# A change to a kernel

A Trainium2 kernel in raw Bass. Each change is traced through the code before it is run; then its result is given, and at the end why.

## The inputs

From the reference program:

~~~python
D_MODEL = 1024
BATCH = 1
SEQ = 256
DEPTH = 2
GRID_W = 64
CTX_LEN = 256
LN_EPS = 1e-5
D_CONV = 512
CONV_WIDTH = 31
N_Q_HEADS = 8
N_KV_HEADS = 2
HEAD_DIM = 64
WINDOW = 128
BLOCK = 128
ROPE_BASE = 10000.0
D_ATTN = N_Q_HEADS * HEAD_DIM
D_KV = N_KV_HEADS * HEAD_DIM
N_MLSTM_HEADS = 4
MLSTM_HEAD_DIM = 128
D_MLSTM = N_MLSTM_HEADS * MLSTM_HEAD_DIM
CHUNK = 64
N_GATE_COLS = 2 * 2 * N_MLSTM_HEADS
N_BRANCHES = 3
IN_SPLITS = (2 * D_CONV, D_ATTN, D_KV, D_KV, D_MLSTM, D_MLSTM, D_MLSTM, D_MLSTM, N_GATE_COLS, N_BRANCHES * D_MODEL)
D_IN = 2 * D_CONV + D_ATTN + 2 * D_KV + 4 * D_MLSTM + N_GATE_COLS + N_BRANCHES * D_MODEL
N_EXPERTS = 16
N_GROUPS = 4
EXPERTS_PER_GROUP = N_EXPERTS // N_GROUPS
TOP_K = 2
D_EXPERT = 512
kernel_name = "hybrid_conv_swa_mlstm_moe_dit"
_drawn_inputs = setup_inputs
def setup_inputs(seed: int = 0) -> dict:
    key = jax.random.key(seed)
    ks = iter(jax.random.split(key, 40))
    f32 = jnp.float32
    def nrm(shape, scale):
        return jax.random.normal(next(ks), shape, f32) * scale
    D = D_MODEL
    beta = (8.0 * DEPTH) ** -0.25
    f_bias = jnp.linspace(3.0, 6.0, N_MLSTM_HEADS, dtype=f32)
    ig_b = nrm((DEPTH, 2, N_MLSTM_HEADS), 0.1)
    fg_b = f_bias + nrm((DEPTH, 2, N_MLSTM_HEADS), 0.1)
    return {
        "x": nrm((BATCH, SEQ, D), 1.0),
        "c": nrm((BATCH, D), 1.0),
        "ctx": nrm((BATCH, CTX_LEN, D), 1.0),
        "c_ctx": nrm((D,), 1.0),
        "ln_in_g": 1.0 + nrm((D,), 0.02),
        "ln_in_b": nrm((D,), 0.02),
        "w_router": nrm((D, N_EXPERTS), D ** -0.5),
        "b_router": nrm((N_EXPERTS,), 0.01),
        "w_mod": nrm((DEPTH, D, 6 * D), D ** -0.5),
        "b_mod": nrm((DEPTH, 6 * D), 0.02),
        "w_in": nrm((DEPTH, D, D_IN), D ** -0.5),
        "conv_w": nrm((DEPTH, CONV_WIDTH, D_CONV), CONV_WIDTH ** -0.5),
        "conv_b": nrm((DEPTH, D_CONV), 0.02),
        "conv_ln_g": 1.0 + nrm((DEPTH, D_CONV), 0.02),
        "conv_ln_b": nrm((DEPTH, D_CONV), 0.02),
        "w_a_out": nrm((DEPTH, D_CONV, D), D_CONV ** -0.5),
        "attn_sink": nrm((DEPTH, N_Q_HEADS), 0.5),
        "w_b_out": nrm((DEPTH, D_ATTN, D), D_ATTN ** -0.5),
        "mlstm_gate_b": jnp.stack([ig_b, fg_b], axis=2),
        "mlstm_norm_g": 1.0 + nrm((DEPTH, D_MLSTM), 0.02),
        "w_c_out": nrm((DEPTH, D_MLSTM, D), D_MLSTM ** -0.5),
        "w_out": nrm((DEPTH, D, D), beta * D ** -0.5),
        "ln1_g": 1.0 + nrm((DEPTH, D), 0.02),
        "ln1_b": nrm((DEPTH, D), 0.02),
        "moe_w_gu": nrm((DEPTH, N_EXPERTS, D, 2 * D_EXPERT), D ** -0.5),
        "moe_w_dn": nrm((DEPTH, N_EXPERTS, D_EXPERT, D), beta * D_EXPERT ** -0.5),
        "ln2_g": 1.0 + nrm((DEPTH, D), 0.02),
        "ln2_b": nrm((DEPTH, D), 0.02),
    }
def setup_inputs(seed=0):
    import zlib
    import numpy as np
    out = dict(_drawn_inputs(seed))
    spreads = {}
    factors = {'conv_b': 6.042,
     'conv_ln_g': 7.382,
     'conv_ln_b': 8.0,
     'attn_sink': 22.82,
     'mlstm_norm_g': 7.351}
    for name, (base, spread) in spreads.items():
        noise = np.random.default_rng([zlib.crc32(name.encode()), seed]).standard_normal(out[name].shape)
        drawn = base * np.exp(spread * noise) if base else spread * noise
        out[name] = __import__('jax').numpy.asarray(drawn.astype(out[name].dtype))
    for name, factor in factors.items():
        out[name] = (out[name] * factor).astype(out[name].dtype)
    return out
~~~

## The kernel

This version passes the check below. Parts that the changes do not touch are left out, as marked.

~~~python
from contextlib import ExitStack
import numpy as np
import concourse.bass as bass
from concourse import mybir
F32 = mybir.dt.float32
ALU = mybir.AluOpType
ACT = mybir.ActivationFunctionType
AX_X = mybir.AxisListType.X
P = 128
D = 1024
KD = D // P
DEPTH = 2
S_LAT, S_CTX = 256, 256
T = S_LAT + S_CTX
TT = T // P
D_CONV, TAPS = 512, 31
PAD = TAPS // 2
CT = D_CONV // P
# ... lines 19 to 21 left out
NE, NG, EPG, DE, TOP_K = 16, 4, 4, 512, 2
# ... lines 23 to 26 left out
K_SCALE = MH ** -0.5
# ... lines 28 to 30 left out
BANKS = 8
ROTATED = 7
MOD_BANK = 7
CAP = P // 4
QUAD = P // CAP
NX = KD + FT
MAX_BLOCKS = 48
# ... lines 38 to 41 left out
SH1, SC1, G1, SH2, SC2, G2 = 0, 8, 16, 24, 32, 40
N_MOD = 6 * KD
# ... lines 44 to 113 left out
def psum_order():
    order = [("c",), ("prep",)]
    order += [("tr1", 0, 0, k) for k in range(KD // 2)]
    order += [("tr1", 0, 1, k) for k in range(2)] + [("modt", 0)]
    for l in range(DEPTH):
        nt = token_tiles(l)
# ... lines 120 to 155 left out
        for h in range(nt // 2):
            order += [("tr2", l, h, k) for k in range(KD // 2)]
            order += [("nat", l, 0, c) for c in range(2)] if h else []
# ... lines 159 to 168 stand in the diff
        if b is None:
            b, turn = turn % ROTATED, turn + 1
        place[key] = (b, uses[b])
        uses[b] += 1
    return order, place
# ... lines 174 to 180 stand in the diff
    rows = [np.stack([token + 1, 2 * token + c + 1, 0 * token], 2).reshape(P, 3 * TT) for c in range(2)]
    return np.concatenate([blocks_from, places, *rows, p // CAP - QUAD, block_row], 1).astype(np.float32)
def host_constants():
    nf = DH // 4
    inv = ROPE_BASE ** (-np.arange(nf, dtype=np.float32) / np.float32(nf))
    pos = np.arange(S_LAT)
    row, col = pos // GRID_W, pos % GRID_W
    d = np.arange(P) % DH
    ang = np.where((d < DH // 2)[:, None], row[None, :], col[None, :]).astype(np.float32) * inv[d % nf][:, None]
    second = (d % (2 * nf)) >= nf
    cos, sin = np.cos(ang), np.where(second[:, None], np.sin(ang), -np.sin(ang))
    partner = np.arange(P) + np.where(second, -nf, nf)
    perm = np.zeros((P, P), np.float32)
# ... lines 194 to 209 left out
def build(nc, a, out):
    order, place = psum_order()
    with ExitStack() as ctx:
        def sb(name, shape):
            return ctx.enter_context(nc.sbuf_tensor(name, shape, F32))
        H = sb("H", [P, TT, D])
# ... lines 216 to 218 left out
        upad = sb("upad", [P, CT, 2, S_LAT + 2 * PAD])
        convT = sb("convT", [P, CT, T])
        qkT = sb("qkT", [P, 6, T])
        v_tok = sb("v_tok", [P, TT, NKV * DH])
        mqk = sb("mqk", [P, 8, T])
# ... lines 224 to 228 left out
        ident = sb("ident", [P, P])
        perm = sb("perm", [P, P])
        before = sb("before", [P, P])
# ... lines 232 to 279 left out
        y_row = ctx.enter_context(nc.sbuf_tensor("y_row", [P, MAX_BLOCKS], mybir.dt.uint32))
        expert_id = ctx.enter_context(nc.sbuf_tensor("expert_id", [1, MAX_BLOCKS], mybir.dt.int32))
        blocks_to = ctx.enter_context(nc.sbuf_tensor("blocks_to", [1, NE], mybir.dt.int32))
        n_blocks = [blocks(l) for l in range(DEPTH)]
        n_quads = [block_quads(l) for l in range(DEPTH)]
        us = nc.dram_tensor("us", [T, D], F32).ap()
        ys = nc.dram_tensor("ys", [T * TOP_K * QUAD, D // QUAD], F32).ap()
# ... lines 287 to 297 left out
        y_tok = [buf.rearrange("p a b -> p (a b)")[:, u * 2 * D:(u + 1) * 2 * D] for buf in (arena[:, :, :], yab[:, :, :])
# ... lines 299 to 308 left out
        o += 2 * TT * (MAX_BLOCKS + 1)
        in_block = routing[:, o:o + 2 * TT * MAX_BLOCKS].rearrange("p (c t b) -> p c t b", c=2, t=TT)
        o += 2 * TT * MAX_BLOCKS
# ... lines 312 to 317 left out
        table = routing[:, o:o + 3 * MAX_BLOCKS]
        o += 3 * MAX_BLOCKS
        no_row = routing[:, o:o + MAX_BLOCKS]
        o += MAX_BLOCKS
# ... lines 322 to 338 stand in the diff
        hT_blk = v_tok[:, 0:2, :]
        staging = [buf[:, 2 * x:2 * x + 2, :].rearrange("p a b -> p (a b)") for buf in (yab, uT, arena) for x in range(4)]
        ln_rows = mo_tok[:, :, :, :].rearrange("p a b c -> p (a b c)")
        ln_g, ln_b = ln_rows[:, 0:D], ln_rows[:, D:2 * D]
        def ln_rows_of(w):
            return (ln_g, ln_b) if w % 2 == 0 else g_rows
        g_rows = [qkT[:, 4:6, :].rearrange("p a b -> p (a b)"),
                  upad[:, :, :, :].rearrange("p a b c -> p (a b c)")[:, 0:D]]
        tri_buf = upad[:, :, :, :].rearrange("p a b c -> p (a b c)")[:, 0:2 * TT * P]\
            .rearrange("p (u s t) -> p u s t", u=2, s=TT)
        r_cover = convT[0:1, 0:2, :].rearrange("p a b -> p (a b)")[:, 0:MAX_BLOCKS * NE].rearrange("p (b e) -> p b e", e=NE)
        mod_rows = upad[:, :, :, :].rearrange("p a b c -> p (a b c)")[:, 2 * TT * P:2 * TT * P + 512]
        router_rows = upad[:, :, :, :].rearrange("p a b c -> p (a b c)")[:, 2 * TT * P:2 * TT * P + T]
# ... lines 352 to 355 left out
        psum = [ctx.enter_context(nc.psum_tensor(f"psum{b}", [P, 512], F32)) for b in range(BANKS)]
        def sem(name):
            return ctx.enter_context(nc.semaphore(name))
# ... lines 359 to 366 left out
        rows_used = sem("ln_rows_used")
# ... lines 368 to 386 left out
        G_BANK, D_BANK, H_BANK, X_BANK = (0, 1), (2, 3), (4, 5), (6, 7)
        quads_ready = [sem(f"quad_transposes_ready{i}") for i in range(2)]
        quads_drained = [sem(f"quad_transposes_drained{i}") for i in range(2)]
        up_drained = sem("block_up_drained")
        silu_ready = sem("block_silu_ready")
        hidT_ready, hidT_drained = sem("block_hidden_transposed"), sem("block_hidden_drained")
        down_drained = sem("block_down_drained")
# ... lines 394 to 398 left out
        us_stored = [sem(f"token_rows_stored{t}") for t in range(TT)]
        route_row_loaded, routed = sem("routing_constants_loaded"), sem("slot_rows_ready")
# ... lines 401 to 406 stand in the diff
            return psum[place[key][0]]
        def wait_ready(eng, *key):
# ... lines 409 to 412 left out
        def wait_drained(eng, *key):
            eng.wait_ge(drained[place[key][0]], place[key][1] + 1)
        def ready_of(*key):
            return ready[place[key][0]]
        def drained_of(*key):
# ... lines 418 to 423 stand in the diff
            return sum((n + 1 - u) // 2 for n in n_blocks[:l])
        win = [a["w_in"][l].rearrange("(k p) n -> p k n", p=P) for l in range(DEPTH)]
# ... lines 426 to 522 left out
        def _(sp):
            def load(key):
# ... lines 525 to 527 left out
                if kind == "mod":
                    u, half = key[2:]
# ... lines 530 to 539 left out
                elif kind == "kk":
# ... lines 541 to 543 left out
                    for dst, src in copies[2:4]:
                        sp.dma_start(dst, src).then_inc(k_copy_loaded, 16)
# ... lines 546 to 560 left out
                for dst, src in pairs:
                    sp.dma_start(dst, src).then_inc(loaded[s], 16)
            def load_when_free(key):
                n = index[key]
                if key == ("a", 1, 0):
                    for t in range(2):
                        sp.wait_ge(gathered[t], 16)
# ... lines 568 to 579 left out
            def load_expert(l):
                parts = expert_parts(l)
                for x in range(NX):
# ... lines 583 to 585 left out
                    sp.dma_start(ring[:, n % NS, (x % 2) * D:(x % 2 + 1) * D], parts[x][0]).then_inc(w_loaded[x], 16)
                nt = token_tiles(l)
                for e in range(1, NE):
                    for x in range(4 if e == 1 else 0, NX):
# ... lines 590 to 593 left out
                        elif x == 8:
                            sp.wait_ge(quads_ready[1], quad_base[l] + 1)
# ... lines 596 to 598 left out
            for dst, src in first_small:
                sp.dma_start(dst, src).then_inc(c_rows_loaded, 16)
# ... lines 601 to 613 left out
            for t in range(2):
                sp.wait_ge(h_ready, sum(NORM_TILES) - 1 + t)
                sp.dma_start(out[0, t * P:(t + 1) * P, :], H[:, t, :]).then_inc(out_sent, 16)
# ... lines 617 to 622 left out
        def _(pool):
            def load_norm_rows(w):
                pool.wait_ge(rows_used, w)
# ... lines 626 to 628 left out
            def dispatch_and_collect(l):
                nt, nb, nquad = token_tiles(l), n_blocks[l], n_quads[l]
# ... lines 631 to 637 left out
                def gather_quad(p):
                    if p >= 3:
                        pool.wait_ge(quads_ready[1], quad_base[l] + p - 1)
                    pool.indirect_dma_start(x_blk[:, p % 2, :], None, us, bass.IndirectOffsetOnAxis(x_row[:, p:p + 1], 0),
                                            bounds_check=T - 1, oob_is_err=False)\
                        .then_inc(quad_loaded[p % 2], 16)
                pool.wait_ge(routed, 2 * l + 1)
# ... lines 645 to 655 stand in the diff
                    if b >= 2:
                        pool.wait_ge(hidT_ready, base + b - 1)
                    nc.gpsimd.tensor_tensor(hid_blk[:, u, :], gated_blk[:, u, :], silu_blk[:, u, :], ALU.mult)\
                        .then_inc(up_drained, 1)
                hidden(0)
                for b in range(nb):
                    if b + 1 < nb:
# ... lines 663 to 675 stand in the diff
                               a[name].rearrange("b (t p) d -> p (b t) d", p=P)).then_inc(x_loaded[tile], 16)
            wait_ready(pool, "gate", 0, 0)
# ... lines 678 to 680 left out
            for dst, src in setup:
                pool.dma_start(dst, src).then_inc(setup_loaded, 16)
            for l in range(DEPTH):
# ... lines 684 to 693 left out
                pool.dma_start(route_row, a["k_route"]).then_inc(route_row_loaded, 16)
# ... lines 695 to 705 left out
        def _(pe):
            def mm(dst, lhsT, rhs, start=True, stop=True):
                return nc.tensor.matmul(dst, lhsT, rhs, start=start, stop=stop)
# ... lines 709 to 726 left out
            for l in range(DEPTH):
                nt = token_tiles(l)
                n = nt * P
                def modulation(x):
                    if x is None:
                        return
                    m, u, half = x
# ... lines 734 to 751 left out
                def transposes(which, h, first=0, last_k=KD // 2):
                    pe.wait_ge(h_ready, 2 * (norm_halves(2 * l + which) + h + 1))
# ... lines 754 to 817 left out
                for c in range(4):
                    wait_slot(pe, "mqk", l, c)
# ... lines 820 to 896 left out
                wait_bank(pe, "cols", l)
                for i in range(8):
                    src = grow[0:64, 5 if i < 4 else 6, (i % 4) * P:(i % 4 + 1) * P]
                    last = nc.tensor.transpose(bank("cols", l)[:, i * 64:(i + 1) * 64], src, ident[0:64, 0:64])
                done(last, "cols", l)
                for t in range(8):
                    wait_drained(pe, "mqk", l, t)
# ... lines 904 to 906 left out
                for i in range(len(UNITS) + 2):
# ... lines 908 to 913 left out
                    if 0 <= i - 2 < len(UNITS):
# ... lines 915 to 917 left out
                        for half in range(nt // 2):
                            wait_bank(pe, "hv", l, m, half)
# ... lines 920 to 951 left out
                for j in range(KD):
                    cols = (j % 2) * P
# ... lines 954 to 968 left out
                def gate_rows(which, first):
                    for g in gate_groups(l):
                        wait_drained(pe, "modt", g)
                    for c in range(nt):
                        key = ("g1" if which == 0 else "g2", l, c)
                        wait_bank(pe, *key)
                        for j in range(4):
                            last = mm(bank(*key)[:, j * P:(j + 1) * P],
                                      modT[:, l, first + 4 * (c % 2) + j, c // 2:c // 2 + 1].broadcast_to([P, P]),
                                      ident[:, :])
                        done(last, *key)
# ... lines 980 to 999 left out
                for h in range(nt // 2):
# ... lines 1001 to 1005 left out
                    for k in range(KD):
# ... lines 1007 to 1009 left out
                        last = mm(bank(*key)[q:q + 32, 0:256], wrouter[:, k, :], uT[:, k, h * 256:(h + 1) * 256],
# ... lines 1011 to 1015 left out
                for t in range(nt):
                    last = mm(bank("scores", l)[:, t * NE:(t + 1) * NE], router_rows[:, t * P:(t + 1) * P],
                              select[:, 0:NE])
                done(last, "scores", l)
                for t in range(nt // 2 - 1, nt):
# ... lines 1021 to 1026 stand in the diff
                mm(b[:, 0:(nt + 1) * NE], before[:, :], r_rank[:, 0:nt + 1, :].rearrange("p t e -> p (t e)"), True, False)
                for s in range(1, nt + 1):
                    last = mm(b[:, s * NE:(nt + 1) * NE], ones_mean[:, :],
# ... lines 1030 to 1039 left out
                def first_quad():
# ... lines 1041 to 1044 left out
                    pe.wait_ge(drained[X_BANK[0]], uses_until(("count", l))[X_BANK[0]])
                    if l == 0:
                        pe.wait_ge(mod_kept, len(MOD_GROUPS))
                    for i in range(2):
                        if quad_base[l]:
                            pe.wait_ge(quads_drained[i], quad_base[l])
# ... lines 1051 to 1055 left out
                        last.then_inc(quads_ready[i], 1)
                first_quad()
                pe.wait_ge(told_ready, l + 1)
                wait_bank(pe, "table", l)
                for c in range(2):
                    for t in range(nt):
                        for q in range(QUAD):
                            last = mm(bank("table", l)[q * CAP:(q + 1) * CAP, 0:3 * MAX_BLOCKS], in_place[:, c, t, :],
                                      told[:, c, t, :, :].rearrange("p s b -> p (s b)"), (c, t) == (0, 0),
                                      (c, t) == (1, nt - 1))
                done(last, "table", l)
                if l == 0:
                    modulation_columns(3)
                final = uses_until(("modt", 3) if l == 0 else ("table", l))
# ... lines 1070 to 1085 stand in the diff
                    for k in pieces:
# ... lines 1087 to 1113 stand in the diff
                    loads_before = loads
                    if b:
                        up(b - 1, (6, 7), loads_before)
                    if b < nb:
                        e = pe.value_load(expert_id[0:1, b:b + 1], min_val=0, max_val=NE - 1)
                        loads = e * 16 + 16 * (NE * l + 1)
                        if b % QUAD == 0:
                            for i in range(2):
                                pe.wait_ge(quads_drained[i], qbase + b // QUAD + 1)
                        if base + b >= 2:
                            pe.wait_ge(up_drained, base + b - 1)
                        up(b, (0, 1, 2), loads)
                        if b == 0:
                            for bk, use in final.items():
                                pe.wait_ge(drained[bk], use)
                    if b:
# ... lines 1130 to 1143 stand in the diff
            def link(ins):
                chain[0] += 1
                ins.then_inc(act_chain, 1)
                act.wait_ge(act_chain, chain[0])
            f = nc.scalar.activation
            for dst, src in small:
                act.dma_start(dst, src).then_inc(rows_loaded, 16)
            wait_drained(act, "c")
            f(cT[:, :, MOD_AT:MOD_AT + 2], cT[:, :, MOD_AT:MOD_AT + 2], ACT.Silu).then_inc(c_ready, 1)
# ... lines 1153 to 1157 left out
            for l in range(DEPTH):
                nt = token_tiles(l)
                n = nt * P
                def keep_rows(g):
# ... lines 1162 to 1164 left out
                    f(mod_rows, psum[MOD_BANK][:, :], ACT.Copy).then_inc(mod_kept, 1)
# ... lines 1166 to 1214 left out
                for t in (4, 5, 0, 1, 2, 3):
                    w = T if t >= 4 else n
                    wait_ready(act, "qk", l, t)
                    f(qkT[:, t, 0:w], bank("qk", l, t)[:, 0:w], ACT.Copy).then_inc(drained_of("qk", l, t), 1)
# ... lines 1219 to 1222 left out
                for t in range(8):
                    w = n if t < 4 else T
                    wait_ready(act, "mqk", l, t)
                    f(mqk[:, t, 0:w], bank("mqk", l, t)[:, 0:w], ACT.Copy,
                      scale=1.0 if t < 4 else K_SCALE).then_inc(drained_of("mqk", l, t), 1)
# ... lines 1228 to 1247 left out
                f(grow[0:64, 6, :], grow[0:64, 4, :], ACT.Exp, scale=-1.0).then_inc(gate_em, 1)
                wait_drained(act, "mean", l)
                f(sq[:, :, 0:n], convT[:, :, 0:n], ACT.Square).then_inc(sq_ready, 1)
                act.wait_ge(rows_used, 2 * l + 1)
# ... lines 1252 to 1255 left out
                for j in range(CT):
                    f(yab[:, j, 0:n], convT[:, j, 0:n], ACT.Silu, bias=smallT[:, l, N_MOD + 8 + j:N_MOD + 9 + j],
                      scale=smallT[:, l, N_MOD + 4 + j:N_MOD + 5 + j]).then_inc(ya_ready, 1)
# ... lines 1259 to 1286 left out
                for t in range(nt):
                    wait_ready(act, "yb_rows", l, t)
                    f(yab[:, 4:8, t * P:(t + 1) * P], bank("yb_rows", l, t)[:, :].rearrange("p (c q) -> p c q", c=4),
                      ACT.Copy).then_inc(drained_of("yb_rows", l, t), 1)
# ... lines 1291 to 1308 left out
                f(hstat[:, 2, 0:NH * nt], hstat[:, 1, 0:NH * nt], ACT.Sqrt, bias=eps[:, :], scale=1.0 / MH)\
                    .then_inc(hstd, 1)
                for h in range(NH):
                    wait_ready(act, "yc", l, h)
                    f(yc[:, h, 0:n], bank("yc", l, h)[:, 0:n], ACT.Copy).then_inc(drained_of("yc", l, h), 1)
# ... lines 1314 to 1319 left out
                            .then_inc(drained_of(key, l, j), 1)
                def gate_rows(which):
# ... lines 1322 to 1328 stand in the diff
                wait_ready(act, "scores", l)
                f(r_sc[:, 0:nt, :], bank("scores", l)[:, 0:nt * NE].rearrange("p (t e) -> p t e", t=nt),
                  ACT.Sigmoid).then_inc(drained_of("scores", l), 1)
                for t in range(nt // 2 - 1, nt):
# ... lines 1333 to 1383 stand in the diff
        @block.vector
        def _(dve):
            v = nc.vector
            chain = [0]
            def link(ins):
                chain[0] += 1
                ins.then_inc(dve_chain, 1)
                dve.wait_ge(dve_chain, chain[0])
# ... lines 1392 to 1417 left out
            def gain_and_bias(w, t):
                l, which = divmod(w, 2)
                g_row, b_row = ln_rows_of(w)
                dve.wait_ge(ln_loaded, 32 * (w + 1))
                wait_ready(dve, "tr2" if which else "tr1", l, t // 2, KD // 2 - 1)
# ... lines 1423 to 1427 left out
                else:
                    ins.then_inc(rows_used, 1)
                    dve.wait_ge(rows_used, w + 1)
            def fold_norm(w):
                l, which = divmod(w, 2)
                sh, sc = (SH1, SC1) if which == 0 else (SH2, SC2)
                scale, shift = modT[:, l, sc:sc + KD, :], modT[:, l, sh:sh + KD, :]
# ... lines 1435 to 1451 left out
            for l in range(DEPTH):
# ... lines 1453 to 1455 left out
                def modulation(g):
                    wait_ready(dve, "modt", g)
                    group = MOD_GROUPS[g]
                    cols = bank("modt", g)[:, 0:8 * len(group)].rearrange("p (j s c) -> p j s c", j=4, c=2)
# ... lines 1460 to 1471 left out
                def modulate(which):
                    dve.wait_ge(folded, 2 * l + which + 1)
# ... lines 1474 to 1516 left out
                for t in range(6):
# ... lines 1518 to 1521 left out
                    v.tensor_tensor(qkT[:, t, 0:S_LAT], qkT[:, t, 0:S_LAT], partner, ALU.add).then_inc(rope_ready, 1)
# ... lines 1523 to 1558 left out
                v.tensor_tensor(convT[:, :, 0:n], convT[:, :, 0:n],
                                yab[:, 0:1, 0:n].broadcast_to([P, CT, n]), ALU.mult).then_inc(scaled_ready, 1)
# ... lines 1561 to 1578 left out
                            ins = v.scalar_tensor_tensor(s_buf[:, b, :], bank("S", l, i)[:, :], A_SCALE, band[:, qt, :],
                                                         ALU.mult, ALU.add)
                        else:
                            ins = v.tensor_scalar(s_buf[:, b, k0:k1], bank("S", l, i)[:, k0:k1], A_SCALE, None, ALU.mult)
# ... lines 1583 to 1600 left out
                wait_ready(dve, "cols", l)
                v.tensor_copy(gate_cols[:, :, :], bank("cols", l)[:, :].rearrange("p (i r) -> p i r", i=8))\
                    .then_inc(drained_of("cols", l), 1)
                wait_drained(dve, "cols", l)
# ... lines 1605 to 1624 left out
                def outputs(i):
                    h, d = UNITS[i]
                    r = 32 * d + h
                    for half in range(nt // 2):
                        b = bank("hv", l, i, half)
                        wait_ready(dve, "hv", l, i, half)
# ... lines 1631 to 1635 left out
                        for t in range(2):
                            dst = hacc[:, 2 * half + t, h, :]
# ... lines 1638 to 1642 left out
                        last.then_inc(drained_of("hv", l, i, half), 1)
                        wait_drained(dve, "hv", l, i, half)
# ... lines 1645 to 1674 left out
                for j in range(KD):
                    for b, (key, gkey) in enumerate((("ya", "bga"), ("yb", "bgb"), ("yc_", "bgc"))):
                        wait_ready(dve, key, l, j)
                        wait_drained(dve, gkey, l, j)
                        dst = merged[:, j, 0:n] if b == 0 else sig[:, 6, 0:n]
# ... lines 1680 to 1688 left out
                for h in range(nt // 2):
                    for c in range(4):
# ... lines 1691 to 1696 left out
                        hh = H[:, 2 * h:2 * h + 2, c * 256:(c + 1) * 256]
                        g = g_rows[h][:, c * 256:(c + 1) * 256].unsqueeze(1).broadcast_to([P, 2, 256])
# ... lines 1699 to 1701 left out
                        link(v.tensor_tensor(hh, hh, tmp, ALU.add))
                    norm_half(2 * l + 1, h)
# ... lines 1704 to 1709 stand in the diff
                rk = r_rank[:, 0:nt, :].rearrange("p t (g e) -> p t g e", g=NG)
                link(v.tensor_tensor(r_sel[:, 0:nt, :], r_sc[:, 0:nt, :],
                                     b_router[:, :].unsqueeze(1).broadcast_to([P, nt, NE]), ALU.add))
# ... lines 1713 to 1751 left out
                nb, steps = n_blocks[l], nt * P // CAP - 1
# ... lines 1753 to 1793 left out
                for c in range(2):
                    v.scalar_tensor_tensor(in_place[:, c, 0:nt, :],
                                           r_place[:, c, 0:nt].unsqueeze(2).broadcast_to([P, nt, CAP]), float(CAP),
                                           place_in_block.unsqueeze(1).broadcast_to([P, nt, CAP]), ALU.add, ALU.is_equal)
                    last = v.tensor_tensor(told[:, c, 0:nt, :, :],
                                           in_block[:, c, 0:nt, :].unsqueeze(2).broadcast_to([P, nt, 3, MAX_BLOCKS]),
                                           r_told[:, c, 0:nt, :].unsqueeze(3).broadcast_to([P, nt, 3, MAX_BLOCKS]), ALU.mult)
                last.then_inc(told_ready, 1)
                dve.wait_ge(quads_ready[1], quad_base[l] + 1)
                v.tensor_copy(xT_blk[:, 0, 4:8, :], psum[X_BANK[1]][:, :].rearrange("p (k t) -> p k t", k=4))\
                    .then_inc(quads_drained[1], 1)
# ... lines 1805 to 1822 stand in the diff
                    before_e = dve.value_load(blocks_to[0:1, e - 1:e], min_val=1, max_val=n_blocks[l])
                    for x in range(NX):
                        dve.wait_ge(w_staged[x], 16 * ((NE - 1) * l + e))
                        dve.wait_ge(w_used[x], before_e + blk_base[l])
                        n = index[("expert", l, x // 2)]
                        v.tensor_copy(ring[:, n % NS, (x % 2) * D:(x % 2 + 1) * D], staging[x]).then_inc(w_loaded[x], 16)
# ... lines 1829 to 1836 stand in the diff
                    link(v.tensor_tensor(y, y, g_rows[t // 2], ALU.mult))
                    link(v.tensor_tensor(H[:, t, :], H[:, t, :], y, ALU.add))
# ... lines 1839 to 1847 left out
            for t in range(2):
# ... lines 1849 to 1852 left out
                v.scalar_tensor_tensor(H[:, t, :], H[:, t, :], rstd[:, t:t + 1], ln_b, ALU.mult, ALU.add).then_inc(h_ready, 1)
# ... lines 1854 to 1870 left out
~~~

## The check

Each version is built for the chip and then run in the instruction-level simulator with its race detector on. The run must end, and the outputs must be finite and agree with the reference within bounds. A version can fail by a data race, a semaphore race, a deadlock, NaN or inf, wrong values, a read of memory that it has not written, or a refusal by the build. The simulator fills memory that was never written with NaN and refuses most reads of bytes that still belong to an earlier tile.

## Change 1, to the kernel above

~~~diff
--- before.py
+++ after.py
@@ -159,10 +159,11 @@
             order += [("router", l, h)]
         order += [("scores", l)]
         order += [("nat", l, t, c) for t in range(nt // 2 - 1, nt) for c in range(2)]
+        order += [("g2", l, c) for c in range(nt) if l]
         order += [("count", l)]
         order += [("table", l)]
         order += [("modt", 3)] if l == 0 else []
-        order += [("g2", l, c) for c in range(nt)]
+        order += [("g2", l, c) for c in range(nt) if l == 0]
     place, uses, turn = {}, [0] * ROTATED, 0
     for key in order:
         b = fixed_bank(key)
@@ -174,7 +175,7 @@
 def route_constants():
     p = np.arange(P)[:, None]
     blocks_from = np.broadcast_to(CAP * np.arange(MAX_BLOCKS + 1)[None, :], (P, MAX_BLOCKS + 1))
-    places = np.broadcast_to(np.arange(P)[None, :], (P, P))
+    places = np.broadcast_to(np.arange(S_LAT)[None, :], (P, S_LAT))
     token = p + P * np.arange(TT)[None, :]
     block_row = np.broadcast_to(np.concatenate([np.arange(MAX_BLOCKS), CAP * np.arange(1, QUAD * TT)])[None, :],
                                 (P, MAX_BLOCKS + QUAD * TT - 1))
@@ -322,17 +323,19 @@
         x_row_f, y_row_f = routing[:, o:o + MAX_BLOCKS], routing[:, o + MAX_BLOCKS:o + 2 * MAX_BLOCKS]
         assert o + 2 * MAX_BLOCKS <= 7 * T
         w_slot = table[:, 2 * MAX_BLOCKS:3 * MAX_BLOCKS]
-        route_row = mqk[:, 7, 0:MAX_BLOCKS + 1 + P + 6 * TT + 1 + MAX_BLOCKS + QUAD * TT - 1]
+        route_row = mqk[:, 7, 0:MAX_BLOCKS + 1 + S_LAT + 6 * TT + 1 + MAX_BLOCKS + QUAD * TT - 1]
         o = MAX_BLOCKS + 1
-        block_from, place_row = route_row[:, 0:o], route_row[:, o:o + P]
-        place_in_block = place_row[:, 0:CAP]
-        o += P
+        block_from, latent_row = route_row[:, 0:o], route_row[:, o:o + S_LAT]
+        place_row, place_in_block = latent_row[:, 0:P], latent_row[:, 0:CAP]
+        o += S_LAT
         r_told = route_row[:, o:o + 6 * TT].rearrange("p (c t s) -> p c t s", c=2, s=3)
         o += 6 * TT
         quarter_row, block_ids, block_ends = route_row[:, o:o + 1], route_row[:, o + 1:o + 1 + MAX_BLOCKS], route_row[:, o + 1 + MAX_BLOCKS:]
         x_blk = convT[:, :, :].rearrange("p a b -> p (a b)").rearrange("p (u d) -> p u d", u=2)
         xT_blk = mo_tok[:, :, :, :].rearrange("p a b c -> p (a b c)").rearrange("p (u k t) -> p u k t", u=2, k=KD)
         y_blk = qkT[:, 0, :].rearrange("p (u c) -> p u c", u=2)
+        to_token = qkT[:, 1, :].rearrange("p (u t) -> p u t", u=2)
+        g2_last = upad[:, :, :, :].rearrange("p a b c -> p (a b c)")[:, D:2 * D]
         silu_blk = qkT[:, 2, 0:2 * P].rearrange("p (u c) -> p u c", u=2)
         gated_blk = qkT[:, 2, 2 * P:4 * P].rearrange("p (u c) -> p u c", u=2)
         hid_blk = qkT[:, 3, 0:2 * P].rearrange("p (u c) -> p u c", u=2)
@@ -401,6 +404,7 @@
         y_stored = [sem(f"block_output_stored{u}") for u in range(2)]
         picked, counted, told_ready = sem("choices_ready"), sem("slots_ready"), sem("slots_told")
         first_told = sem("first_quad_told")
+        to_token_ready, block_added = sem("block_to_token_ready"), sem("block_added_to_tokens")
         gathered = [sem(f"outputs_gathered{t}") for t in range(TT)]
         dve_chain, act_chain, out_sent = sem("dve_chain"), sem("act_chain"), sem("out_sent")
         def bank(*key):
@@ -418,6 +422,16 @@
             return drained[place[key][0]]
         blk_base = [sum(n_blocks[:l]) for l in range(DEPTH)]
         quad_base = [sum(n_quads[:l]) for l in range(DEPTH)]
+        def up_bank(l, b):
+            return psum[G_BANK[b % 2]][:, 0:2 * P]
+        def down_bank(l, b):
+            return psum[D_BANK[0 if l else b % 2]][:, 0:2 * P]
+        def hidden_bank(l, b):
+            return psum[D_BANK[1] if l else H_BANK[b % 2]][:, 0:P]
+        def quad_bank(l, p, i):
+            return psum[D_BANK[1]] if l and p else psum[X_BANK[i]]
+        def token_bank(t, half):
+            return psum[4 + 2 * t + half]
         def quads_before(l, u):
             return sum((n - 1 + u) // 2 for n in n_quads[:l])
         def stores_before(l, u):
@@ -645,11 +659,14 @@
                 for t in range(nt):
                     pool.wait_ge(us_stored[t], 16 * (l + 1))
                 gather_quad(1)
-                pool.wait_ge(routed, 2 * l + 2)
-                if l:
-                    for t in range(TT):
-                        pool.wait_ge(gathered[t], 16)
+                if l == 0:
+                    pool.wait_ge(routed, 2)
                 base = blk_base[l]
+                def block_to_token(b):
+                    if b >= 2:
+                        pool.wait_ge(block_added, b - 1)
+                    nc.gpsimd.tensor_scalar(to_token[:, b % 2, :], latent_row, x_row_f[:, b:b + 1], w_slot[:, b:b + 1],
+                                            ALU.is_equal, ALU.mult).then_inc(to_token_ready, 1)
                 def hidden(b):
                     u = b % 2
                     pool.wait_ge(silu_ready, base + b + 1)
@@ -663,13 +680,16 @@
                         hidden(b + 1)
                     if b % QUAD == 0 and b // QUAD + 2 < nquad:
                         gather_quad(b // QUAD + 2)
+                    if l:
+                        block_to_token(b)
+                        continue
                     pool.wait_ge(down_drained, base + b + 1)
                     pool.indirect_dma_start(ys, bass.IndirectOffsetOnAxis(y_row[:, b:b + 1], 0), y_blk[:, b % 2, :], None,
                                             bounds_check=QUAD * TOP_K * T - 1, oob_is_err=False)\
                         .then_inc(y_stored[b % 2], 16)
                 pool.wait_ge(up_ready, blk_base[l] + nb)
-                for t in range(nt):
-                    pool.wait_ge(gathered[t], 16 * (l + 1))
+                for t in range(nt if l == 0 else 0):
+                    pool.wait_ge(gathered[t], 16)
                 load_norm_rows(2 * l + 2)
             for tile, (name, n) in enumerate((("x", S_LAT // P), ("ctx", S_CTX // P))):
                 pool.dma_start(H[:, 2 * tile:2 * tile + 2, :],
@@ -1021,6 +1041,8 @@
                     natural(t)
                 if l == 0:
                     modulation(MOD_HALVES[3][0])
+                else:
+                    gate_rows(1, G2)
                 pe.wait_ge(picked, l + 1)
                 wait_bank(pe, "count", l)
                 b = bank("count", l)
@@ -1070,16 +1092,17 @@
                 pe.wait_ge(drained[G_BANK[0]], final[G_BANK[0]])
                 nb, nquad = n_blocks[l], n_quads[l]
                 base, qbase = blk_base[l], quad_base[l]
-                def quad_transposes(p):
+                def quad_transposes(p, i):
                     u = p % 2
                     pe.wait_ge(quad_loaded[u], 16 * (quads_before(l, u) + (p + 1) // 2))
-                    for i in range(2):
-                        if qbase + p:
-                            pe.wait_ge(quads_drained[i], qbase + p)
-                        for k in range(4):
-                            last = nc.tensor.transpose(psum[X_BANK[i]][:, k * P:(k + 1) * P],
-                                                       x_blk[:, u, (4 * i + k) * P:(4 * i + k + 1) * P], ident[:, :])
-                        last.then_inc(quads_ready[i], 1)
+                    pe.wait_ge(quads_drained[i], qbase + p)
+                    if l:
+                        pe.wait_ge(quads_drained[1 - i], qbase + p + i)
+                        pe.wait_ge(hidT_drained, base + QUAD * (p - 1) + 1 + i)
+                    for k in range(4):
+                        last = nc.tensor.transpose(quad_bank(l, p, i)[:, k * P:(k + 1) * P],
+                                                   x_blk[:, u, (4 * i + k) * P:(4 * i + k + 1) * P], ident[:, :])
+                    last.then_inc(quads_ready[i], 1)
                 def part(x):
                     return ring[:, index[("expert", l, x // 2)] % NS, (x % 2) * D:(x % 2 + 1) * D]
                 def up(b, pieces, loads):
@@ -1087,27 +1110,43 @@
                         pe.wait_ge(w_loaded[k], loads)
                         w = part(k).rearrange("p (g n) -> p g n", g=2)
                         for q in range(QUAD):
-                            last = mm(psum[G_BANK[b % 2]][q * CAP:(q + 1) * CAP, 0:2 * P],
+                            last = mm(up_bank(l, b)[q * CAP:(q + 1) * CAP, :],
                                       xT_blk[:, (b // QUAD) % 2, k, (b % QUAD) * CAP:(b % QUAD + 1) * CAP],
                                       w[:, :, q * P:(q + 1) * P], k == 0, k == KD - 1)
                         last.then_inc(w_used[k], 1)
                 def hidden_transposes(b):
                     pe.wait_ge(up_drained, base + b + 1)
-                    if base + b >= 2:
-                        pe.wait_ge(hidT_drained, base + b - 1)
-                    nc.tensor.transpose(psum[H_BANK[b % 2]][:, 0:P], hid_blk[:, b % 2, :], ident[:, :])\
+                    if l:
+                        pe.wait_ge(hidT_drained, base + b)
+                        for i in range(2):
+                            pe.wait_ge(quads_drained[i], qbase + min((b + QUAD - 1 - i) // QUAD, nquad - 1) + 1)
+                    elif b >= 2:
+                        pe.wait_ge(hidT_drained, b - 1)
+                    nc.tensor.transpose(hidden_bank(l, b), hid_blk[:, b % 2, :], ident[:, :])\
                         .then_inc(hidT_ready, 1)
                 def down(b, loads):
                     pe.wait_ge(hidT_drained, base + b + 1)
-                    if base + b >= 2:
-                        pe.wait_ge(down_drained, base + b - 1)
+                    if l:
+                        pe.wait_ge(down_drained, base + b)
+                    elif b >= 2:
+                        pe.wait_ge(down_drained, b - 1)
                     for x in range(FT):
                         pe.wait_ge(w_loaded[KD + x], loads)
                         for q in range(QUAD):
-                            last = mm(psum[D_BANK[b % 2]][q * CAP:(q + 1) * CAP, 0:2 * P],
+                            last = mm(down_bank(l, b)[q * CAP:(q + 1) * CAP, :],
                                       hT_blk[:, b % 2, x * CAP:(x + 1) * CAP],
                                       part(KD + x)[:, q * 2 * P:(q + 1) * 2 * P], x == 0, x == FT - 1)
                         last.then_inc(w_used[KD + x], 1)
+                def add_to_tokens(b):
+                    pe.wait_ge(down_drained, base + b + 1)
+                    pe.wait_ge(to_token_ready, b + 1)
+                    for t in range(nt):
+                        for q in (0, 2, 1, 3):
+                            rows = slice(q * CAP, (q + 1) * CAP)
+                            last = mm(token_bank(t, q // 2)[:, (q % 2) * 2 * P:(q % 2 + 1) * 2 * P],
+                                      to_token[rows, b % 2, t * P:(t + 1) * P], y_blk[rows, b % 2, :],
+                                      b == 0 and q % 2 == 0, b == nb - 1 and q % 2 == 1)
+                    last.then_inc(block_added, 1)
                 pe.wait_ge(counted, l + 1)
                 loads = None
                 for b in range(nb + 1):
@@ -1130,14 +1169,19 @@
                         hidden_transposes(b - 1)
                     if b < nb:
                         up(b, (3, 4), loads)
-                        if b % QUAD == 0 and b // QUAD + 1 < nquad:
-                            quad_transposes(b // QUAD + 1)
+                        if b % QUAD in (1, 2) and b // QUAD + 1 < nquad:
+                            quad_transposes(b // QUAD + 1, b % QUAD - 1)
+                    if l and b >= 2:
+                        add_to_tokens(b - 2)
                     if b:
                         down(b - 1, loads_before)
                     if b < nb:
                         up(b, (5,), loads)
                 pe.wait_ge(down_drained, base + nb)
-                gate_rows(1, G2)
+                if l == 0:
+                    gate_rows(1, G2)
+                else:
+                    add_to_tokens(nb - 1)
         @block.scalar
         def _(act):
             chain = [0]
@@ -1322,7 +1366,8 @@
                     for c in range(nt // 2 * 2):
                         key = ("g1" if which == 0 else "g2", l, c)
                         wait_ready(act, *key)
-                        f(g_rows[c // 2][:, (c % 2) * 512:(c % 2 + 1) * 512], bank(*key)[:, :], ACT.Copy)\
+                        dst = g2_last if which and l else g_rows[c // 2]
+                        f(dst[:, (c % 2) * 512:(c % 2 + 1) * 512], bank(*key)[:, :], ACT.Copy)\
                             .then_inc(drained_of(*key), 1)
                 gate_rows(0)
                 norm_and_modulate(1)
@@ -1333,51 +1378,58 @@
                     natural(t)
                 if l == 0:
                     keep_rows(3)
+                else:
+                    gate_rows(1)
                 nb, nquad = n_blocks[l], n_quads[l]
                 base, qbase = blk_base[l], quad_base[l]
                 def quad_copy(p, i):
                     act.wait_ge(quads_ready[i], qbase + p + 1)
                     if p >= 2:
                         act.wait_ge(up_ready, base + QUAD * (p - 1))
-                    f(xT_blk[:, p % 2, 4 * i:4 * i + 4, :], psum[X_BANK[i]][:, :].rearrange("p (k t) -> p k t", k=4), ACT.Copy)\
+                    f(xT_blk[:, p % 2, 4 * i:4 * i + 4, :], quad_bank(l, p, i)[:, :].rearrange("p (k t) -> p k t", k=4), ACT.Copy)\
                         .then_inc(quads_drained[i], 1)
                 def hidden_copy(b):
                     act.wait_ge(hidT_ready, base + b + 1)
                     if b >= 2:
                         act.wait_ge(down_ready, base + b - 1)
-                    f(hT_blk[:, b % 2, :], psum[H_BANK[b % 2]][:, 0:P], ACT.Copy).then_inc(hidT_drained, 1)
+                    f(hT_blk[:, b % 2, :], hidden_bank(l, b), ACT.Copy).then_inc(hidT_drained, 1)
                 def silu(b):
                     act.wait_ge(up_ready, base + b + 1)
                     if b >= 2:
                         act.wait_ge(up_drained, base + b - 1)
-                    f(silu_blk[:, b % 2, :], psum[G_BANK[b % 2]][:, 0:P], ACT.Silu)
-                    f(gated_blk[:, b % 2, :], psum[G_BANK[b % 2]][:, P:2 * P], ACT.Copy).then_inc(silu_ready, 1)
+                    f(silu_blk[:, b % 2, :], up_bank(l, b)[:, 0:P], ACT.Silu)
+                    f(gated_blk[:, b % 2, :], up_bank(l, b)[:, P:2 * P], ACT.Copy).then_inc(silu_ready, 1)
                 def output(b):
                     act.wait_ge(down_ready, base + b + 1)
                     u = b % 2
+                    if l:
+                        if b >= 2:
+                            act.wait_ge(block_added, b - 1)
+                        f(y_blk[:, u, :], down_bank(l, b), ACT.Copy).then_inc(down_drained, 1)
+                        return
                     if b >= 2:
-                        act.wait_ge(y_stored[u], 16 * (stores_before(l, u) + b // 2))
-                    f(y_blk[:, u, :], psum[D_BANK[u]][:, 0:2 * P], ACT.Copy, scale=w_slot[:, b:b + 1]).then_inc(down_drained, 1)
+                        act.wait_ge(y_stored[u], 16 * (b // 2))
+                    f(y_blk[:, u, :], down_bank(l, b), ACT.Copy, scale=w_slot[:, b:b + 1]).then_inc(down_drained, 1)
                 f(table_row[:, :], eps[:, :], ACT.Silu)
                 quad_copy(0, 0)
                 for b in range(nb + 1):
                     if b:
                         silu(b - 1)
                         hidden_copy(b - 1)
-                    if b % QUAD == 0 and b // QUAD + 1 < nquad:
-                        quad_copy(b // QUAD + 1, 0)
-                        quad_copy(b // QUAD + 1, 1)
+                    if b < nb and b % QUAD in (1, 2) and b // QUAD + 1 < nquad:
+                        quad_copy(b // QUAD + 1, b % QUAD - 1)
                     if b == 1:
                         act.wait_ge(routed, 2 * l + 1)
                     if b:
                         output(b - 1)
-                for u in range(2):
-                    act.wait_ge(y_stored[u], 16 * stores_before(l + 1, u))
-                for t in range(nt):
-                    act.dma_start(y_tok[t], ys[TOP_K * QUAD * P * t:TOP_K * QUAD * P * (t + 1), :].rearrange("(p r) d -> p (r d)", p=P))\
-                        .then_inc(gathered[t], 16)
-                act.wait_ge(rows_used, 2 * l + 2)
-                gate_rows(1)
+                if l == 0:
+                    for u in range(2):
+                        act.wait_ge(y_stored[u], 16 * stores_before(l + 1, u))
+                    for t in range(nt):
+                        act.dma_start(y_tok[t], ys[TOP_K * QUAD * P * t:TOP_K * QUAD * P * (t + 1), :].rearrange("(p r) d -> p (r d)", p=P))\
+                            .then_inc(gathered[t], 16)
+                    act.wait_ge(rows_used, 2 * l + 2)
+                    gate_rows(1)
             for t in range(2):
                 act.wait_ge(ln_var, norm_halves(2 * DEPTH) + t + 1)
                 f(sd[:, t:t + 1], mv[:, t:t + 1, 1], ACT.Sqrt, bias=eps[:, :]).then_inc(ln_std, 1)
@@ -1704,6 +1756,8 @@
                 modulate(1)
                 v.memset(gate_cols[:, 0:4, :], 0.0)
                 v.memset(gate_cols[:, 6, :], 0.0)
+                if l:
+                    v.memset(convT[:, :, :], 0.0)
                 link(v.memset(r_rank[:, nt, :], 0.0))
                 wait_drained(dve, "scores", l)
                 rs = r_sel[:, 0:nt, :].rearrange("p t (g e) -> p t g e", g=NG)
@@ -1805,18 +1859,15 @@
                 wait_ready(dve, "table", l)
                 v.tensor_copy(table, bank("table", l)[:, 0:3 * MAX_BLOCKS]).then_inc(drained_of("table", l), 1)
                 wait_drained(dve, "table", l)
-                if l:
-                    for u in range(2):
-                        dve.wait_ge(y_stored[u], 16 * stores_before(l, u))
                 link(v.tensor_scalar(no_row, table[:, 0:MAX_BLOCKS], 0.5, NO_ROW, ALU.is_lt, ALU.mult))
                 link(v.scalar_tensor_tensor(x_row_f, table[:, 0:MAX_BLOCKS], -1.0, no_row, ALU.add, ALU.add))
                 for i in range(QUAD):
                     last = v.tensor_copy(x_row[i * CAP:(i + 1) * CAP, :], x_row_f[i * CAP:(i + 1) * CAP, i:MAX_BLOCKS:QUAD])
                 last.then_inc(routed, 1)
-                link(v.tensor_scalar(no_row, no_row, quarter_row, None, ALU.add))
-                link(v.scalar_tensor_tensor(y_row_f, table[:, MAX_BLOCKS:2 * MAX_BLOCKS], float(QUAD), no_row, ALU.mult, ALU.add))
-                v.tensor_copy(y_row[:, :], y_row_f).then_inc(routed, 1)
                 if l == 0:
+                    link(v.tensor_scalar(no_row, no_row, quarter_row, None, ALU.add))
+                    link(v.scalar_tensor_tensor(y_row_f, table[:, MAX_BLOCKS:2 * MAX_BLOCKS], float(QUAD), no_row, ALU.mult, ALU.add))
+                    v.tensor_copy(y_row[:, :], y_row_f).then_inc(routed, 1)
                     modulation(3)
                 dve.wait_ge(counted, l + 1)
                 for e in range(1, NE):
@@ -1829,8 +1880,17 @@
                     if 0 <= e - FIRST_GAIN < nt:
                         gain_and_bias(2 * l + 1, e - FIRST_GAIN)
                 def add_experts(t):
+                    y = y_tok[t][:, 0:D]
+                    if l:
+                        dve.wait_ge(block_added, n_blocks[l])
+                        for half in range(2):
+                            wait_drained(dve, "g2", l, half)
+                            cols = slice(half * 512, (half + 1) * 512)
+                            last = v.tensor_tensor(y[:, cols], token_bank(t, half)[:, :], g2_last[:, cols], ALU.mult)
+                        link(last)
+                        link(v.tensor_tensor(H[:, t, :], H[:, t, :], y, ALU.add))
+                        return
                     dve.wait_ge(gathered[t], 16 * (l + 1))
-                    y = y_tok[t][:, 0:D]
                     link(v.tensor_tensor(y, y, y_tok[t][:, D:2 * D], ALU.add))
                     for c in range(2):
                         wait_drained(dve, "g2", l, 2 * (t // 2) + c)
~~~

### Trace

1. Hunks in order.
   - `psum_order`: layer 1's g2 keys move ahead of `count`.
   - `route_constants`: `places` widens from 128 to 256.
   - Views: `route_row`, `latent_row`, `to_token` (qkT row 1), `g2_last` (upad 1024:2048).
   - New semaphores `to_token_ready` and `block_added`, plus bank helpers.
   - Pool: in layer 1 `block_to_token` replaces the scatter.
   - PE: early g2, split `quad_transposes`, new bank waits, `add_to_tokens`.
   - ACT: g2 goes to `g2_last`, quad copies are split, the output is unscaled, and layer 1 has no gather.
   - DVE: `convT` memset, no `y_row` in layer 1, and `add_experts` reads PSUM.

2. Does the constant row still fit? The widths are 49 + 256 + 24 + 1 + 48 + 15 = 393, within 512. The host's concatenation gives 49 + 256 + 24 + 1 + 63 = 393 in the same order. `place_row` is the first 128 columns and `place_in_block` the first 32, both with their old values.

3. Do the new views overlap live data? upad has 4·2·286 = 2288 columns, so 1024:2048 is in bounds. It overlaps `router_rows` (1024:1536). ACT fills `g2_last` after `wait_ready(act, "scores", l)`, and PE's scores matmuls are the readers of `router_rows`, so that read is over. The w=3 norm rows sit in qkT 4:6 and upad 0:1024, disjoint from `g2_last`; dropping the `rows_used` wait for layer 1 is therefore covered. `to_token` takes qkT row 1, while y_blk, silu/gated and hid use rows 0, 2 and 3.

4. Do the `routed` counts agree? Layer 0 adds 2 and layer 1 adds 1, giving 3. Pool and ACT wait for `2 * l + 1` = 3. Pool's wait for 2l+2 now applies to layer 0 only. `x_row_f` and `table` are finished before the third increment through `link`, so `block_to_token` reads finished data.

5. Is the one-hot right? Table field 0 holds token+1, and `x_row_f` subtracts 1 and adds NO_ROW for empty slots. The table is built in all four 32-partition quarters, so partition 32q+s knows slot s. y_blk partition 32q+s holds slot s, output columns 256q onward. `is_equal` then `mult` by `w_slot` gives the weight at the token column. ACT dropped `scale=w_slot`, so the weight applies once. Empty slots have weight zero times finite y. Layer 1's memset covers stale x_blk, and DVE issues it before the linked work leading to `routed`.

6. PSUM flags, first trip b=0, t=0. q=0 starts bank 4 columns 0:256 and clears the bank's bits. q=2 starts bank 5. q=1 writes bank 4 columns 256:512 without start, onto clear bits, so it overwrites; q=3 does so in bank 5. For b=1 onward all accumulate. No later start enters those banks. The missing stop on the even q has no effect on hardware, as the Trainium skill's PSUM page says of `last_mm`. All 128 output rows are named.

7. Do the row tiles collide? `to_token[rows...]` starts at partitions 0, 64, 32, 96: different row tiles, with q=0 and q=1 both in bank 4 and one matmul between them. The same page records a collision for different row tiles writing one bank × quadrant. Nothing printed waits between them, and in-order completion of matmuls does not prevent simultaneous writes. This remains open as a hazard on silicon. Whether the simulator's detector separates two writes of one engine's queue is not shown.

8. Banks 4 to 7 before layer 1's first token write. At b=0 PE waits all of `final` (banks 0 to 6), and both `quads_drained[i]` for quad 0 (banks 6 and 7). `add_to_tokens(0)` runs in trip 2, so it is clear.

9. Bank 3 is shared by hidden transposes and quads p ≥ 1.
   - Trip 1: hidden 0 is transposed, then quad (1,0) waits hidT_drained base+1, quads_drained[0] and [1] at qbase+1.
   - Trip 2: hidden 1 waits quads_drained[0] ≥ qbase + min(4//4, ...) + 1 = qbase+2, so quad (1,0) is drained; for i=1 it is 3//4 = 0, qbase+1. Then quad (1,1) waits hidT_drained base+2 and quads_drained[0] ≥ qbase+2.
   - Trip 3: hidden 2 waits both at qbase+2.
   - Trip 6: quad (2,1) waits hidT_drained base+6, matching hidden 5 just issued.
   - Last: `nquad - 1` caps the term, and any existing p has 4(p-1)+2 < nb.

   ACT in trip 2 does silu 1, hidden_copy 1, quad_copy(1,1): the same order as PE. No cycle appears.

10. Reuse of x_blk and xT_blk. A gather of quad p ≥ 3 waits quads_ready[1] ≥ quad_base+p-1, so quad p-2 is transposed in both halves, half 1 coming last. Quad p=3 is issued in Pool's trip 4 and needs quad 1, transposed in trips 1 and 2. `quad_copy` with p=2 waits up_ready base+4, when blocks 0 to 3 are done.

11. New pipeline in trip b=5. `add_to_tokens(3)` waits down_drained base+4 (output 3, ACT trip 4) and to_token_ready 4 (Pool iteration 3, after hidden(4)). Pool's iteration 3 waits block_added ≥ 2, from add(1) in PE trip 3. `output(4)` waits block_added ≥ 3, from add(2) in PE trip 4. `down(4)` waits down_drained base+4. All producers precede. At the end, trip nb adds nb-2 and the tail adds nb-1, reaching block_added = nb, the DVE wait.

12. DVE's `add_experts` multiplies one PSUM input by `g2_last` after both g2 drains. y lies in staging buffers whose last reads are earlier DVE copies. H gets the product. Pool's final norm rows go to mo_tok after up_ready, so xT_blk is free.

13. Rotation: moving g2 shifts layer 1's `count` by two banks. `first_quad` occupies bank 6 between it and `table`, waiting only up to `count`. Would `table` land in bank 6 over undrained transposes? `fixed_bank` and much of the order are left out, so the bank cannot be computed. `wait_bank` counts rotated uses only, on what is printed. Issue order matches: PE and ACT both place g2 after natural and before count.

14. Legality: the Pool op reads and writes SBUF only, and its two scalars are both fp32. Matmul starts 0/32/64/96 are legal, with lhsT [32,128], rhs [32,256] and a half-bank output.

15. Weighing. No certain fault is found. Open are the row-tile writes into one bank (step 7) and the unseen placement of `table` (step 13); either would appear as a race. The riskiest checked access is the shared bank 3, closed by `pe.wait_ge(quads_drained[i], qbase + min((b + QUAD - 1 - i) // QUAD, nquad - 1) + 1)` with the `hidT_drained` wait in `quad_transposes`. The forecast is a pass.

Verdict before the run: it passes the check (chance of passing: 70 in 100).

### Result

The version failed with a data race.

~~~text
PsumBankConflict: PSUM bank conflict (core 0): PE WRITE(psum4) and the earlier PE WRITE(psum4) both use PSUM bank 4, partitions 0-31, and nothing orders them: the earlier instruction is PE instruction #5164 and engine PE is only synchronized with PE instructions through #5151. PSUM collision: two Tensor Engine matmuls from different row tiles (stationary operands at SBUF partitions 0 and 32, tiling mode 32x128) write the same PSUM bank quadrant (partitions 0-127 and 0-127) without ordering. The PE array runs different row tiles of one tiling mode concurrently; on trn2 this is NRT error 1004 (PSUM_COLLISION) at 4 or more fp32 columns per matmul and silently wrong sums at 1-2 columns.
Prior Instruction I-9495 :  PE Matmult wait:S[block_to_token_ready]>=1 out=[dt.float32@psum4_set:[[512, 128], [1, 256]]] in=[dt.float32@qkT_set:[[3072, 32], [1, 256]], dt.float32@qkT_set+512:[[3072, 32], [1, 128]]] start_tensor_calc=True stop_tensor_calc=False tile_size=(32, 128) tile_position=(0, 0) 
Current Instruction I-9497 :  PE Matmult out=[dt.float32@psum4_set+256:[[512, 128], [1, 256]]] in=[dt.float32@qkT_set+98304:[[3072, 32], [1, 256]], dt.float32@qkT_set+98816:[[3072, 32], [1, 128]]] start_tensor_calc=False stop_tensor_calc=False tile_size=(32, 128) tile_position=(32, 0) 
~~~

## Trying a fix

Step 7 found it: `psum4` takes I-9495 from row tile 0 and I-9497 from row tile 32, with PE synchronized only through #5151. Giving each quarter q its own bank, 4+q, with both token tiles as its halves, leaves one row tile per bank and needs no wait.

~~~diff
--- before.py
+++ after.py
@@ -431,6 +431,6 @@
         def quad_bank(l, p, i):
             return psum[D_BANK[1]] if l and p else psum[X_BANK[i]]
-        def token_bank(t, half):
-            return psum[4 + 2 * t + half]
+        def token_bank(q, t):
+            return psum[4 + q][:, t * 2 * P:(t + 1) * 2 * P]
         def quads_before(l, u):
             return sum((n - 1 + u) // 2 for n in n_quads[:l])
@@ -1142,9 +1142,9 @@
                     pe.wait_ge(to_token_ready, b + 1)
                     for t in range(nt):
-                        for q in (0, 2, 1, 3):
+                        for q in range(QUAD):
                             rows = slice(q * CAP, (q + 1) * CAP)
-                            last = mm(token_bank(t, q // 2)[:, (q % 2) * 2 * P:(q % 2 + 1) * 2 * P],
+                            last = mm(token_bank(q, t),
                                       to_token[rows, b % 2, t * P:(t + 1) * P], y_blk[rows, b % 2, :],
-                                      b == 0 and q % 2 == 0, b == nb - 1 and q % 2 == 1)
+                                      b == 0 and t == 0, b == nb - 1 and t == nt - 1)
                     last.then_inc(block_added, 1)
                 pe.wait_ge(counted, l + 1)
@@ -1886,6 +1886,7 @@
                         for half in range(2):
                             wait_drained(dve, "g2", l, half)
-                            cols = slice(half * 512, (half + 1) * 512)
-                            last = v.tensor_tensor(y[:, cols], token_bank(t, half)[:, :], g2_last[:, cols], ALU.mult)
+                        for q in range(QUAD):
+                            cols = slice(q * 2 * P, (q + 1) * 2 * P)
+                            last = v.tensor_tensor(y[:, cols], token_bank(q, t), g2_last[:, cols], ALU.mult)
                         link(last)
                         link(v.tensor_tensor(H[:, t, :], H[:, t, :], y, ALU.add))
~~~

Banks 4 to 7 now each receive token sums from one row tile only. At b=0 the t=0 matmul clears its bank and t=1 overwrites the other half on clear bits; later blocks add. The four 256-column reads match the new layout, and `block_added` still follows every write. The remaining risk is a fault later in layer 1 that the early stop hid, such as a race in the shared bank 3. A pass is expected. Chance of passing: 82 in 100.

The patched version passed the check.

The pass confirms that one row tile per bank, 4+q, removes the conflict, and that no later fault shows in the simulator; the patched version was not run on a chip. It cures the fault: the row tiles no longer share a bank, no wait is added, and no part of the change is given up. The split of the DVE product into four 256-column pieces was not run alone.

## Why change 1 failed

The deciding rule is in the message and in the Trainium skill's page "PSUM — Partial Sum Buffer": different row tiles may not write one bank and quadrant at once, and software must order them. Disjoint columns do not help.

Before the change, the printed expert matmuls in `up` and `down` split their outputs by `q` but contracted all 128 partitions, so they were column tiles and never different row tiles.

A chip would be harmed too: at 256 columns both sources give error 1004.

The trace in hindsight. Step 7 reached the exact pair and cited the collision rule. It then left the matter as "a hazard on silicon" because "Whether the simulator's detector separates two writes of one engine's queue is not shown", and step 15 forecast a pass.

What went unchecked was the weight of its own finding. The check names a race detector, and the page says these writes need software synchronization. The printed `for q in (0, 2, 1, 3)` loop contains no wait and runs for every block and both values of t, so the missing order holds on every schedule. That outweighs an undecided detector question.

Step 6 ended with nothing wrong in the flags, and that holds, but flags do not separate row tiles. Step 13 raised the placement of `table` as a second possible fault. The patched version leaves that placement untouched and passed the simulator, which found no fault there.

To carry over. When a change splits a contraction into partition slices that form row tiles, list the operands' start partition, the PSUM bank and the output quadrants for each matmul: two different row tiles of one tiling mode that write one bank and quadrant are a fault unless the second waits for the first to complete, whatever the columns or issue order.
